# A change to a kernel

A Trainium2 kernel in raw Bass. Each change is traced through the code before it is run; then its result is given, and at the end why.

## The inputs

From the reference program:

~~~python
D_MODEL = 1024
BATCH = 1
SEQ = 1024
DEPTH = 1
DEC_BATCH = 8
DEC_SEQ = 4
PAST_LEN = 2048
PAGE_SIZE = 128
D_MIX = D_MODEL
D_A = D_MIX // 2
D_B = D_MIX - D_A
H_A = 4
DV_A = D_A // H_A
DK_A = DV_A // 2
H_B = 4
DH_B = D_B // H_B
CONV_W = 4
CHUNK = 64
Q_BLOCK = 128
PLE_DIM = 256
EPS = 1e-6
D_IN = 4 * D_A + 3 * D_B
SPLITS = [D_A, 2 * D_A, 3 * D_A, 4 * D_A, 4 * D_A + D_B, 4 * D_A + 2 * D_B]
kernel_name = "hymba_diffattn_mlstm_step"
~~~

The reference program's inputs, by name, type and shape:

~~~text
x_prompt: float32 [1, 1024, 1024]
x_sample: float32 [8, 4, 1024]
cache_k: float32 [1, 160, 128, 4, 128]
cache_v: float32 [1, 160, 128, 4, 128]
state_conv: float32 [1, 8, 3, 512]
state_C: float32 [1, 8, 4, 128, 128]
state_n: float32 [1, 8, 4, 128]
state_m: float32 [1, 8, 4]
page_table: int32 [8, 16]
p_prompt: float32 [1, 1, 1024, 256]
p_sample: float32 [1, 8, 4, 256]
norm_pre_g: float32 [1, 1024]
norm_post_g: float32 [1, 1024]
w_in: float32 [1, 1024, 3584]
lam_q1: float32 [1, 64]
lam_k1: float32 [1, 64]
lam_q2: float32 [1, 64]
lam_k2: float32 [1, 64]
attn_norm_g: float32 [1, 512]
conv_w: float32 [1, 4, 512]
conv_b: float32 [1, 512]
w_q_b: float32 [1, 4, 128, 128]
w_k_b: float32 [1, 4, 128, 128]
w_v_b: float32 [1, 4, 128, 128]
w_if: float32 [1, 1536, 8]
b_if: float32 [1, 8]
mlstm_norm_g: float32 [1, 512]
mlstm_skip: float32 [1, 512]
w_out: float32 [1, 1024, 1024]
ple_w: float32 [1, 256, 1024]
ple_gate_w: float32 [1, 1024, 1024]
ple_norm_g: float32 [1, 1024]
~~~

## The kernel

This version passes the check below. Parts that the changes do not touch are left out, as marked.

~~~python
import concourse.bass as bass
from concourse import mybir
from contextlib import ExitStack
F32 = mybir.dt.float32
F32R = mybir.dt.float32r
I32 = mybir.dt.int32
BF16 = mybir.dt.bfloat16
ALU = mybir.AluOpType
ACT = mybir.ActivationFunctionType
AX = mybir.AxisListType
P = 128
D = 1024
H = 4
DH = 128
SEQ = 1024
NSEQ, STEPS = 8, 4
SMP = NSEQ * STEPS
TOK = SEQ + SMP
KC = D // P
NT = 28
CH = SEQ // P
# ... lines 22 to 27 left out
PLE = 256
EPS = 1e-6
# ... lines 30 to 32 left out
KSCALE = DH ** -0.5
QSCALE = 64 ** -0.5
PARAMS = 11
QA, KA, VA, ZA, XB, OB, ZB = (4 * n for n in range(7))
HALF = SEQ // 2
FIRST = HALF + SMP
# ... lines 39 to 44 left out
XT = [(t * P, P) for t in range(CH)] + [(SEQ, SMP)]
HEAD = [0, 1, 2, 3, 8, 4, 5, 6, 7]
# ... lines 47 to 57 left out
TILES = [7, 6, 5, 4, 3, 2, 1, 0]
# ... lines 59 to 62 left out
BATCHES, PACK = 2, 4
# ... lines 64 to 83 left out
    before, now = PARTS[u - 1] if 1 <= u <= UNITS else 0, PARTS[u] if u < UNITS else 0
# ... lines 85 to 92 left out
for pos in range(POSITIONS):
# ... lines 94 to 100 left out
    elif n < len(COST):
        n = KEY_STEPS + (len(COST) - KEY_STEPS) * (pos - first + 1) // (VALUES_END - first + 1)
    elif n < STEPS_OF_DECODE and pos % 2:
        n += 1
    DECODED.append(n)
assert DECODED[-1] == STEPS_OF_DECODE
VALUES_BEFORE = [sum(VALUE_STEP[m] < DECODED[CH + PHASES * u] for m in range(KEY_STEPS)) for u in range(UNITS)]
KORDER = [0, 1, 2, 3, 4, 6, 7, 5]
def at(u, phase):
    return CH + PHASES * u + phase
# ... lines 111 to 117 stand in the diff
    return 0 if i in (4, 6) else 7
def back_bank(i):
    return 1 if 4 <= i < CH - 1 else 6
def back_unit(i):
# ... lines 122 to 132 left out
def program(nc, io):
    ctx = ExitStack()
    with ctx:
# ... lines 136 to 139 left out
        ps = ctx.enter_context(nc.psum_tensor("ps", [P, 8, 512], F32))
        ident = sb("ident", [P, P])
# ... lines 142 to 144 left out
        place_pack = sb("place_pack", [P, BATCHES, P])
        mask_pack = sb("mask_pack", [P, 48])
        small = sb("small", [P, 160])
        sumsq, rstd, mhalf = small[:, 0:9], small[:, 16:25], small[:, 32:33]
# ... lines 149 to 168 left out
        def tok(tile, t0, n, rows=slice(0, P)):
            if t0 >= SEQ:
                return U0[rows, tile, HALF + t0 - SEQ:HALF + t0 - SEQ + n]
            return U0[rows, tile, t0:t0 + n] if t0 < HALF else U1[rows, tile, t0 - HALF:t0 - HALF + n]
        u1_end = (nc.sbuf_base + 31) // 32 * 32
        u1_base = u1_end - NT * HALF * 4
        u0_base = u1_base - NT * FIRST * 4
        top = [u1_end]
        def place(name, shape, dt=F32, offset=None):
            size = 2 if dt == BF16 else 4
            for n in shape[1:]:
                size *= n
            size = (size + 31) // 32 * 32
            if offset is None:
                offset = top[0]
                top[0] += size
            return nc.alloc_sbuf_tensor_at(name, shape, dt, offset=offset)
        Caug = place("Caug", [P, H, DH + 1])
        GT = place("GT", [P, P])
        base = top[0]
# ... lines 189 to 249 left out
        on = place("on", [P, 2, 512])
# ... lines 251 to 253 left out
        S = [None, place("S1", [P, PAST + SMP])]
# ... lines 255 to 263 left out
        weights_in = top[0]
        Kr = place("Kr", [P, GROUPS, 512])
        S[0] = place("S0", [P, PAST + SMP])
        kTs = place("kTs", [P, 2, H, GP * PAGE])
        assert top[0] <= base + 2 * KC * (FIRST + HALF) * 4, top[0]
        top[0] = base + 2 * KC * (FIRST + HALF) * 4
        rest_of_tail = top[0]
        Vr = place("Vr", [P, GROUPS, 512])
        q8 = place("q8", [P, NSEQ, H, 32])
        assert top[0] <= nc.sbuf_usable_end, top[0]
        top[0] = u0_base + XB * FIRST * 4
        vtok = place("vtok", [P, CH, 512])
        AO = place("AO", [P, BATCHES, DH])
        assert top[0] <= u0_base + ZB * FIRST * 4
        pp = place("pp", [P, 2, 2, SEQ], offset=u1_base + XB * HALF * 4)
        ktok = place("ktok", [P, CH, 512], offset=u1_base + XB * HALF * 4)
# ... lines 280 to 287 stand in the diff
        prow = place("prow", [P, PLE])
        pTt = place("pTt", [P, 2, P])
        plew = place("plew", [P, 2, D])
        assert top[0] <= nc.sbuf_usable_end, top[0]
        r0 = place("r0", [P, NT, FIRST], F32R, offset=u0_base)
        r1 = place("r1", [P, NT, HALF], F32R, offset=u1_base)
        def rtok(tile, t0, n):
            if t0 >= SEQ:
                return r0[:, tile, HALF + t0 - SEQ:HALF + t0 - SEQ + n]
            return r0[:, tile, t0:t0 + n] if t0 < HALF else r1[:, tile, t0 - HALF:t0 - HALF + n]
        rows = [place(f"rows{n}", [P, D], offset=u0_base + VA * FIRST * 4 + n * D * 4) for n in range(2)]
# ... lines 299 to 308 left out
        wgate_k = [wgate[k // half_k][:, k % half_k, :] for k in range(KC)]
        wgate_lo_k = [wgate_lo[k // half_k][:, k % half_k, :] for k in range(KC)]
        names = """masks_ready gpre_in sumsq_ready rstd_ready h_ready hT_ready hhi_ready hlo_ready whi_ready wlo_ready
# ... lines 312 to 319 left out
            row_min pexp w_done wT_ready wT_stored pv_ready psq prs on_ready onT_ready a_done wgate_in
            y_ready y_x prow_T prow_stored pw_ready x1T_ready gate_ready gate_sig t_done out_ready
            params_in out_sample out_state mean_ready w_step soft_step hist_in row_sq row_rs
# ... lines 323 to 333 stand in the diff
            for n, name in enumerate(steps.split()):
                signal[name], done[name] = (steps_done, 1), (steps_done, n + 1)
        x_in = [sem("x_in0"), sem("x_in1")]
# ... lines 337 to 342 left out
        row_in = [sem(f"row_in{n}") for n in range(3)]
        row_out = [sem(f"row_out{n}") for n in range(3)]
        pr_in = sem("pr_in")
# ... lines 346 to 356 left out
        def _(sp):
            def put(name, out, in_, **more):
                sp.dma_start(out, in_, **more).then_inc(s[name], 16)
            sp.dma_start(gpre, io["norm_pre_g"][0:1, :].broadcast_to([P, D])).then_inc(s["gpre_in"], 16)
            xs = io["x_sample"].rearrange("b t d -> (b t) d")
            def load_x(o):
                t0, n = XT[HEAD[o]]
                src = io["x_prompt"][0, t0:t0 + n, :] if HEAD[o] < CH else xs
                if o >= 2:
                    sp.wait_ge(s["h_ready"], o - 1)
                sp.dma_start(xrow[0:n, o % 2, :], src).then_inc(x_in[o % 2], 16)
# ... lines 368 to 383 left out
            for n, name in enumerate(("lam_q1", "lam_k1", "lam_q2", "lam_k2")):
                sp.dma_start(lamv[:, 64 * n:64 * n + 64], io[name][0:1, :].broadcast_to([P, 64])).then_inc(s["params_in"], 16)
# ... lines 386 to 396 left out
            sp.wait_ge(*done["lam_ready"])
# ... lines 398 to 408 left out
            sp.wait_ge(*done["s_nout"])
# ... lines 410 to 414 left out
            sp.wait_ge(*done["wg_stored"])
# ... lines 416 to 453 left out
            for pos in range(POSITIONS):
# ... lines 455 to 465 left out
                if turn_at == 0:
                    sp.wait_ge(*done["krow_stored"])
                    put("out_sample", io["k_sample"][0].rearrange("b t h d -> (b t) (h d)"), kS[:, :])
                if turn_at == 1:
                    sp.wait_ge(*done["vrow_stored"])
                    put("out_sample", io["v_sample"][0].rearrange("b t h d -> (b t) (h d)"), vS[:, :])
                if turn_at == 2:
                    sp.wait_ge(*done["last3_stored"])
                    put("out_sample", io["conv_prompt"][0, 0], xbP[:, :])
                if 3 <= turn_at < 3 + NSEQ:
                    b = turn_at - 3
                    sp.wait_ge(*done["xbrow_stored"])
                    put("out_sample", io["conv_sample"][0, b], xbS[STEPS * b + 1:STEPS * b + STEPS, :])
                if turn_at == 12:
                    sp.wait_ge(*done["state_stored"])
# ... lines 481 to 484 left out
                if turn_at == 14:
                    put("out_state", io["m_prompt"][0, 0].rearrange("(h o) -> h o", o=1), mcol[:, CH:CH + 1])
# ... lines 487 to 491 left out
                    sp.wait_ge(s["v_used"], VALUES_BEFORE[u])
                    sp.dma_start(wout[:, 2 * n:2 * n + 2, :], out_w[:, 2 * n:2 * n + 2, :]).then_inc(wout_in[n], 16)
            sp.wait_ge(s["vt_ready"], CH)
# ... lines 495 to 514 stand in the diff
            sp.wait_ge(*done["as_done"])
            gate_w = io["ple_gate_w"][0].rearrange("(k p) n -> p k n", p=P)
            for n in range(2):
# ... lines 518 to 532 stand in the diff
            sp.wait_ge(s["out_state"], 48)
            for n in range(2):
# ... lines 535 to 541 stand in the diff
            nc.gpsimd.memset(ones[:, :], 1.0).then_inc(s["zero_ready"], 1)
            nc.gpsimd.memset(mhalf, -0.5).then_inc(s["zero_ready"], 1)
            nc.gpsimd.memset(eps, EPS).then_inc(s["zero_ready"], 1)
            pool.wait_ge(s["zero_ready"], 4)
            nc.gpsimd.affine_select(out=ident[:, :], in_=ident[:, :], compare_op=ALU.not_equal, fill=1.0, base=0,
                                    pattern=[[-1, P]], channel_multiplier=1).then_inc(*signal["ident_ready"])
            def root(mean, out, wait, count, done):
                rows, cols = out.shape
                pool.wait_ge(*wait)
                nc.gpsimd.tensor_tensor(out, mean, eps[0:rows, :].broadcast_to([rows, cols]), ALU.add
                                        ).then_inc(s["mean_ready"], 1)
                pool.wait_ge(s["mean_ready"], count)
                nc.gpsimd.tensor_tensor(out, out, mhalf[0:rows, :].broadcast_to([rows, cols]), ALU.pow
                                        ).then_inc(*(s[done], 1) if done in s else signal[done])
# ... lines 556 to 559 left out
            nc.gpsimd.memset(place_pack[:, :, :], 0.0).then_inc(s["zero_ready"], 1)
# ... lines 561 to 563 left out
            nc.gpsimd.iota(iot[:, 0:1], pattern=[[0, 1]], base=0, channel_multiplier=1).then_inc(s["iota_ready"], 1)
            nc.gpsimd.iota(iot[:, 4:8], pattern=[[1, STEPS]], base=1, channel_multiplier=0).then_inc(s["iota_ready"], 1)
            nc.gpsimd.iota(iot[:, 8:12], pattern=[[8, PACK]], base=0, channel_multiplier=0).then_inc(s["iota_ready"], 1)
# ... lines 567 to 569 left out
            def own_columns(b, m):
                own = place_pack[:, b, :].rearrange("p (h s) -> p h s", h=H)[:, :, 16 * b:16 * b + 16]
                own = own.rearrange("p h (j t) -> p h j t", j=PACK)
# ... lines 573 to 582 left out
            nc.gpsimd.affine_select(out=seqmask, in_=seqmask, compare_op=ALU.is_ge, fill=0.0,
                                    base=STEPS - 1, pattern=[[STEPS, NSEQ]], channel_multiplier=-1
# ... lines 585 to 589 left out
            nc.gpsimd.affine_select(out=map_scale[:, 0:1], in_=map_scale[:, 0:1], compare_op=ALU.is_ge, fill=0.0,
                                    base=63, pattern=[[0, 1]], channel_multiplier=-1).then_inc(s["masks_ready"], 1)
            nc.gpsimd.affine_select(out=map_scale[:, 1:2], in_=map_scale[:, 1:2], compare_op=ALU.is_ge, fill=0.0,
                                    base=-64, pattern=[[0, 1]], channel_multiplier=1).then_inc(s["masks_ready"], 1)
# ... lines 594 to 596 left out
            pool.wait_ge(*done["lam_ready"])
# ... lines 598 to 607 left out
            def chunk(i):
                hf, t0 = divmod(i, H)
# ... lines 610 to 626 left out
            for m in range(2):
                for j in range(PACK):
                    own = q8[:, :, :, 8 * j + 4 * m:8 * j + 4 * m + 4].rearrange("p (b j) h t -> p b j h t", b=BATCHES)
                    nc.gpsimd.tensor_scalar(own[:, :, j, :, :], new_q[:, :, j, :, :], map_scale[:, m:m + 1], 0.0,
                                            ALU.mult, ALU.add).then_inc(s["q8_ready"], 1)
            pool.wait_ge(s["bo_done"], CH)
            pool.wait_ge(s["C_done"], CH)
            pool.wait_ge(*done["xbrow_ready"])
            nc.gpsimd.memset(mask_w[:, :], 0.0).then_inc(*signal["mask_w_zero"])
            pool.wait_ge(*done["mask_w_zero"])
            nc.gpsimd.affine_select(out=mask_w[:, PART - P:PART], in_=mask_w[:, PART - P:PART], compare_op=ALU.is_ge,
                                    fill=NEG, base=0, pattern=[[-1, P]], channel_multiplier=1
                                    ).then_inc(*signal["mask_w_ready"])
# ... lines 640 to 652 left out
            def heads_root(i):
# ... lines 654 to 659 left out
                nc.gpsimd.tensor_tensor(d2, d2, sq, ALU.add).then_inc(s["den_sq"], 1)
                pool.wait_ge(s["den_sq"], 2 * i + 2)
                nc.gpsimd.tensor_tensor(rs, d2, mhalf.broadcast_to([P, H]), ALU.pow).then_inc(s["prs"], 1)
            for pos in range(POSITIONS):
# ... lines 664 to 666 left out
                for n in range(DECODED[pos - 1] if pos else 0, DECODED[pos]):
                    q = FIRST_VALUES.index(n) if n in FIRST_VALUES else VALUES_AT.get(n - 1, KEY_STEPS) + 4
                    if q < VALUES_BY_SP:
                        value_pages(q)
# ... lines 671 to 679 stand in the diff
                hf, first = h_cols(HEAD[o])
                n = XT[HEAD[o]][1]
                act.wait_ge(s["hT_ready"], o + 1)
                for b in range(2):
# ... lines 684 to 687 left out
            def square_x(o):
                t, n = HEAD[o], XT[HEAD[o]][1]
# ... lines 690 to 692 left out
                nc.scalar.activation(square[0:n, :], xrow[0:n, o % 2, :], ACT.Square, scale=D ** -0.5,
                                     accum_out=sumsq[0:n, t:t + 1]).then_inc(s["sumsq_ready"], 1)
# ... lines 695 to 699 left out
            def evict(e):
# ... lines 701 to 704 left out
                if e == 2 * NT:
                    act.wait_ge(*done["s_bo"])
# ... lines 707 to 733 left out
            def copy(out, in_, name, fn=ACT.Copy, **more):
                nc.scalar.activation(out, in_, fn, **more).then_inc(*(s[name], 1) if name in s else signal[name])
# ... lines 736 to 802 left out
            for h in range(H):
                last = nc.scalar.activation(E[0:SMP, h, 0:DH], nd[0:SMP, h, 0:DH], ACT.Square, scale=DH ** -0.5,
                                            accum_out=ss4[0:SMP, h:h + 1])
# ... lines 806 to 869 left out
            act.wait_ge(*done["state_ready"])
            for b in range(2):
                last = nc.scalar.activation(Caug[:, 2 * b:2 * b + 2, :].rearrange("p h d -> p (h d)"), ps[:, 6 + b, 0:258], ACT.Copy,
                                            scale=KSCALE)
            last.then_inc(*signal["state_stored"])
            act.wait_ge(*done["krow_ready"])
            copy(kS[:, :], ps[0:SMP, 4, :], "krow_stored")
            act.wait_ge(*done["vrow_ready"])
            copy(vS[:, :], ps[0:SMP, 5, :], "vrow_stored")
            act.wait_ge(*done["xbrow_ready"])
            copy(xbS[:, :], ps[0:SMP, 6, :], "xbrow_stored")
            act.wait_ge(*done["last3_ready"])
# ... lines 882 to 892 left out
            def decode(n):
# ... lines 894 to 905 left out
                if n == MERGE_STEP:
                    act.wait_ge(*done["as_T_ready"])
                    nc.scalar.activation(AO[:, 0, :], ps[:, 2, 0:P], ACT.Square, scale=DH ** -0.5, accum_out=ss4[:, 0:1]
                                         ).then_inc(*signal["as_norm"])
                if n == MERGE_STEP + 1:
                    act.wait_ge(*done["as_hrs"])
# ... lines 912 to 920 left out
            def head_exp(u):
                i = u // H
                n, slot = (tile_of(u) + 1) * P, u % (2 * H)
                for m in range(2):
                    act.wait_ge(s["row_min"], 2 * PARTS_BEFORE[u + 1] - 1 + m)
                    row = pp[:, u % 2, m, 0:n]
                    if u >= 2 * H and m == 0:
                        act.wait_ge(s["prs"], i - 1)
                    nc.scalar.activation(row, row, ACT.Exp, bias=st[:, slot, m:m + 1], scale=-1.0,
                                         accum_out=st[:, slot, 2 + m:3 + m]).then_inc(s["pexp"], 1)
# ... lines 931 to 936 left out
            def heads_square(i):
# ... lines 938 to 942 left out
                for h in range(H):
                    nc.scalar.activation(on[:, i % 2, h * P:(h + 1) * P], ps[:, pv_bank(i), h * P:(h + 1) * P], ACT.Square,
                                         scale=(DH * EPS) ** -0.5, accum_out=si[:, i % 2, h:h + 1]).then_inc(s["psq"], 1)
            def attend(u, phase):
# ... lines 947 to 952 left out
                if phase == 2 and u >= 5 and u % H == 1:
                    heads_square(u // H - 1)
                if phase == 2 and two(u):
# ... lines 956 to 965 stand in the diff
                k = KORDER[n]
                act.wait_ge(wout_in[k // 2], 16)
                if n == 0:
# ... lines 969 to 974 left out
                copy(wh_k[k][:, :], wout[:, k, :], "w_hi", scale=ag[:, k:k + 1] if k < H else 1.0)
            for pos in range(POSITIONS):
# ... lines 977 to 980 left out
                if pos in (at(28, 1), at(28, 3)):
                    cat_part((pos - at(28, 1)) // 2)
                if pos in WH_AT:
                    wh_part(WH_AT[pos])
                for n in range(DECODED[pos - 1] if pos else 0, DECODED[pos]):
                    decode(n)
            def x1_part(j):
# ... lines 988 to 1030 stand in the diff
            def store_lo(o):
                hf, first = h_cols(HEAD[o])
                n = XT[HEAD[o]][1]
                dve.wait_ge(s["hhi_ready"], o + 1)
# ... lines 1035 to 1039 left out
            def scale_x(o):
                t, n = HEAD[o], XT[HEAD[o]][1]
# ... lines 1042 to 1084 left out
            nc.vector.tensor_scalar(row_4, lam, 1.0, -0.25, ALU.add, ALU.mult).then_inc(s["lam_sum"], 1)
            dve.wait_ge(s["lam_sum"], 9)
            nc.vector.tensor_scalar(sign, iof[:, 2:3], row_4, 1.0, ALU.mult, ALU.add).then_inc(s["lam_sum"], 1)
# ... lines 1088 to 1090 left out
            nc.vector.scalar_tensor_tensor(out=own_row, in0=rowmask, scalar=iof[:, 1:2], in1=rowmask, op0=ALU.mult,
                                           op1=ALU.add).then_inc(s["lam_sum"], 1)
# ... lines 1093 to 1097 left out
            last.then_inc(*signal["lam_ready"])
# ... lines 1099 to 1103 left out
            nc.vector.tensor_copy(wvT[:, :, :], ps[:, 4, :].rearrange("p (h t) -> p h t", h=H)).then_inc(*signal["wvT_stored"])
# ... lines 1105 to 1110 left out
            last.then_inc(*signal["wg_stored"])
            fill()
            dve.wait_ge(s["u_stored"], 8)
            nc.vector.tensor_copy(xpad[:, :, :, 3:7], tok(slice(XB, XB + H), SEQ, SMP).rearrange("p h (b t) -> p h b t", t=STEPS)
                                  ).then_inc(*signal["xpad_new"])
            dve.wait_ge(*done["hist_stored"])
            dve.wait_ge(*done["xpad_new"])
# ... lines 1118 to 1273 left out
            nc.vector.tensor_tensor(z, z, boS[:, :].rearrange("p (h t) -> p h t", h=H), ALU.mult).then_inc(*signal["s_bo"])
# ... lines 1275 to 1418 left out
            def own_values(b):
                dve.wait_ge(s["v_used"], IN_BATCH * (b + 1))
                dve.wait_ge(s["coef_ready"], b + 1)
                for j in range(PACK):
                    out, own = ps[:, 3, j * DH:(j + 1) * DH], coef[:, PACK * b + j:PACK * b + j + 1]
# ... lines 1424 to 1453 left out
            def head_rows(u, c):
# ... lines 1455 to 1462 left out
                for m in range(2):
# ... lines 1464 to 1467 left out
                    if not last:
                        nc.vector.tensor_scalar(pp[:, u % 2, m, first:first + k], score_part(m, k), -QSCALE, -LOWEST,
                                                ALU.mult, ALU.min, accum_out=least).then_inc(s["row_min"], 1)
# ... lines 1471 to 1475 left out
            def head_weights(u):
# ... lines 1477 to 1483 left out
                nc.vector.scalar_tensor_tensor(out=pp[:, u % 2, 0, 0:n], in0=pp[:, u % 2, 1, 0:n], scalar=ratio,
                                               in1=pp[:, u % 2, 0, 0:n], op0=ALU.mult, op1=ALU.add).then_inc(s["w_done"], 1)
# ... lines 1486 to 1491 left out
            def heads_gate(i):
# ... lines 1493 to 1495 left out
                nc.vector.tensor_tensor(z, z, ps[:, back_bank(i), :].rearrange("p (h t) -> p h t", h=H), ALU.mult
                                        ).then_inc(s["a_done"], 1)
# ... lines 1498 to 1516 left out
            def cat_rest(j):
                t0, n = OT[j]
# ... lines 1519 to 1523 left out
            def weight_rest(n, w, lo, before, scale=None):
                k = KORDER[n]
                dve.wait_ge(s["w_hi"], before + n + 1)
                if scale is not None and k < H:
                    nc.vector.scalar_tensor_tensor(out=lo[k], in0=w[k], scalar=scale[:, k:k + 1],
                                                   in1=wh_k[k][:, :].bitcast(F32), op0=ALU.mult, op1=ALU.subtract
                                                   ).then_inc(s["w_lo"], 1)
                else:
                    low(lo[k], w[k], wh_k[k][:, :]).then_inc(s["w_lo"], 1)
            for pos in range(POSITIONS):
                if pos < CH:
                    values_out(pos)
                else:
                    if pos == CH:
                        dve.wait_ge(*done["mask_w_ready"])
# ... lines 1539 to 1541 left out
                if pos in WL_AT:
                    weight_rest(WL_AT[pos], wout_k, wout_lo_k, 0, ag)
# ... lines 1544 to 1546 left out
            def x1_rest(j):
                t0, n = OT[j]
                dve.wait_ge(s["x1T_hi"], j + 1)
                for b in range(2):
# ... lines 1551 to 1559 stand in the diff
                    dve.wait_ge(s["y_x"], j)
                nc.vector.scalar_tensor_tensor(out=sg[0:n, :], in0=ps[0:n, b:b + 2, :].rearrange("p a b -> p (a b)"),
                                               scalar=rstd[0:n, j:j + 1], in1=gpost[0:n, :], op0=ALU.mult, op1=ALU.mult
                                               ).then_inc(s["row_step"], 1)
                dve.wait_ge(s["row_step"], j + 1)
# ... lines 1565 to 1588 stand in the diff
            def turn_h(o):
                t, n = HEAD[o], XT[HEAD[o]][1]
                pe.wait_ge(s["h_ready"], o + 1)
                if o >= 2:
                    pe.wait_ge(s["hlo_ready"], o - 1)
                for k in range(KC):
                    last = nc.tensor.transpose(ps[:, 4 + 2 * (o % 2) + k // 4, (k % 4) * P:(k % 4) * P + n],
                                               hrow[0:n, o % 2, k * P:(k + 1) * P], ident[0:n, 0:n])
                last.then_inc(s["hT_ready"], 1)
            def mm(out, lhsT, rhs, start=True, stop=True, **more):
                return nc.tensor.matmul(out, lhsT, rhs, start=start, stop=stop, **more)
# ... lines 1600 to 1604 left out
            def piece(p):
                w, part = p // 2, p % 2
# ... lines 1607 to 1620 left out
                for k in ks:
                    w_hi, w_lo = whi[:, w % 2, k, :], wlo[:, w % 3, k, :]
# ... lines 1623 to 1643 left out
            nc.tensor.transpose(ps[:, 4, 0:32], vrow[0:32, :], ident[0:32, 0:32]).then_inc(*signal["vecT_ready"])
# ... lines 1645 to 1661 left out
            pe.wait_ge(*done["wvT_stored"])
# ... lines 1663 to 1674 left out
            pe.wait_ge(*done["wg_stored"])
# ... lines 1676 to 1756 left out
            def chunk(i):
                hf, t0 = i // H, i % H * P
# ... lines 1759 to 1843 left out
            for bank, tile, t0, n, name in ((4, KA, SEQ, SMP, "krow_ready"), (5, VA, SEQ, SMP, "vrow_ready"),
                                            (6, XB, SEQ, SMP, "xbrow_ready"), (7, XB, SEQ - 3, 3, "last3_ready")):
# ... lines 1846 to 1918 left out
            def decode(n):
# ... lines 1920 to 1933 left out
                if n == MERGE_STEP + 1:
                    pe.wait_ge(*done["as_n2"])
                    turn(ps[:, 3, 0:P], AO[:, 1, :], "as_T2")
            def prompt_keys_and_values(t):
                if t < 2:
                    pe.wait_ge(*done[("krow_stored", "vrow_stored")[t]])
                    pe.wait_ge(*done[("xbrow_stored", "last3_stored")[t]])
# ... lines 1941 to 1959 left out
            def head_turn(u, c):
                first, k = part_of(u, c)
                if c == 0:
                    pe.wait_ge(s["w_done"], u + 1)
                    if u >= 5 and u % H == 1 and early(u // H - 1):
                        pe.wait_ge(s["a_done"], u // H)
# ... lines 1966 to 1982 left out
            def heads_back(i):
# ... lines 1984 to 1986 left out
                else:
                    pe.wait_ge(s["a_done"], i)
# ... lines 1989 to 2004 left out
            def by_weights(j, bank, w, fresh, name, parts=range(KC)):
                t0, n = OT[j]
                for part in parts:
                    k = KORDER[part]
                    if fresh is not None:
                        pe.wait_ge(s["w_lo"], fresh + part + 1)
                    hi = rtok(k, t0, n)
                    lo = rtok((ZA, ZB)[k // H] + k % H, t0, n)
                    w_hi, w_lo = wh_k[k][:, :], w[k]
                    for step, (rows_in, weights) in enumerate(((hi, w_hi), (hi, w_lo), (lo, w_hi))):
                        for c in range(2):
                            last = mm(ps[0:n, bank + c, :], rows_in, weights[:, c * 512:(c + 1) * 512],
                                      part == 0 and step == 0, part == KC - 1 and step == 2)
                if parts[-1] == KC - 1:
                    last.then_inc(s[name], 1)
            def project_out(j, parts=range(KC)):
                pe.wait_ge(s["cat_lo"], j + 1)
# ... lines 2022 to 2027 stand in the diff
                        pe.wait_ge(s["row_step"], j - 1)
                by_weights(j, 2 * (j % 2), wout_lo_k, 0 if j == 0 else None, "y_ready", parts)
            for pos in range(POSITIONS):
# ... lines 2031 to 2038 left out
                for n in range(DECODED[pos - 1] if pos else 0, DECODED[pos]):
                    decode(n)
                if pos in OUT_AT:
                    project_out(0, OUT_AT[pos])
# ... lines 2043 to 2089 stand in the diff
        ("v_sample", (1, NSEQ, STEPS, H, DH)), ("conv_sample", (1, NSEQ, 3, H * DH)),
        ("C_sample", (1, NSEQ, H, DH, DH)), ("n_sample", (1, NSEQ, H, DH)), ("m_sample", (1, NSEQ, H))]
def kernel(**inputs):
# ... lines 2093 to 2096 left out
    arrays, io = {}, {}
    for name, a in inputs.items():
        a = np.ascontiguousarray(a)
        arrays[f"in_{name}"] = a
        io[name] = nc.dram_tensor(f"in_{name}", a.shape, mybir.dt.from_np(a.dtype), kind="ExternalInput").ap()
    for name, shape in OUTS:
        io[name] = nc.dram_tensor(f"out_{name}", shape, F32, kind="ExternalOutput").ap()
# ... lines 2104 to 2106 left out
~~~

## The check

Each version is built for the chip and then run in the instruction-level simulator with its race detector on. The run must end, and the outputs must be finite and agree with the reference within bounds. A version can fail by a data race, a semaphore race, a deadlock, NaN or inf, wrong values, a read of memory that it has not written, or a refusal by the build. The simulator fills memory that was never written with NaN and refuses most reads of bytes that still belong to an earlier tile. The race detector takes semaphore waits and drains, with what follows from them, as order. Queue order serves between TensorE's matmuls and transposes, except in the row-tile case below; on another engine it does not order a compute instruction's write after an earlier compute instruction's read, whatever the distance. It also counts as data races, when nothing orders them, two engines on one PSUM bank and 32-partition quadrant, reads included; two matmuls from different row tiles of one tiling mode into one bank and quadrant; and two Pool instructions in which different Q7 cores both read or both write the same 16 partitions, the cores being counted from each operand's start partition. A wait on an engine's compute instruction covers its earlier compute instructions. Most reads of SBUF or PSUM bytes last written under another tensor's name are refused, padding included.

## Change 1, to the kernel above

~~~diff
--- before.py
+++ after.py
@@ -111,7 +111,11 @@
 WH_AT = {at(31, 1): 0, at(31, 3): 1, at(32, 0): 2, at(32, 3): 3, at(33, 0): 4, at(34, 0): 5, at(34, 1): 6, at(35, 2): 7}
 WL_AT = {at(31, 3): 0, at(32, 0): 1, at(32, 1): 2, at(33, 0): 3, at(33, 1): 4, at(34, 0): 5, at(34, 1): 6, at(35, 2): 7}
 OUT_AT = {at(32, 3): range(0, 2), at(33, 2): range(2, 5), at(34, 2): range(5, 7), at(35, 2): range(7, 8)}
-OT = [XT[tile] for tile in TILES] + [XT[CH]]
+OWN = 7
+OT = [XT[tile] for tile in TILES]
+OT.insert(OWN, XT[CH])
+GATED = [OWN] + [j for j in range(9) if j != OWN]
+QUARTER = D // 4
 def early(i):
     return i < CH // 2
 def pv_bank(i):
@@ -280,8 +284,12 @@
         wh_k = [place(f"wh{k}", [P, D], F32R, offset=base + (12288 + 4096 * k if k < 5 else (8192, 0, 4096)[k - 5]))
                 for k in range(KC)]
         wout = place("wout", [P, KC, D], offset=weights_in)
-        assert base + KC * D * 4 <= weights_in and weights_in + KC * D * 4 <= rest_of_tail
+        assert base + KC * D * 4 + QUARTER * 4 <= weights_in and weights_in + KC * D * 4 <= rest_of_tail
         top[0] = rest_of_tail
+        own_sg = place("own_sg", [P, QUARTER], offset=u0_base + XB * FIRST * 4 + CH * 512 * 4)
+        own_gple = place("own_gple", [P, QUARTER], offset=base + KC * D * 4)
+        own_sum, own_rstd = small[:, 122:123], small[:, 123:124]
+        same_token = place_pack[:, 0, :]
         sg = place("sg", [P, D])
         junk = place("junk", [P, D], BF16)
         gple = place("gple", [P, D])
@@ -323,11 +331,12 @@
             row_step plew_in gpost_in den_sq w_hi w_lo cat_hi cat_lo x1T_hi x1T_lo""".split()
         s = {n: sem(n) for n in names}
         once = {"pe": """vecT_ready hist_ready nT_ready weights_T folded s_q_proj s_k_proj s_v_proj s_gates s_kvtok s_sqk s_GT
-            s_AB s_inter s_intra s_obT s_nrow s_hT state_ready krow_ready vrow_ready xbrow_ready last3_ready as_T_ready as_T2""",
+            s_AB s_inter s_intra s_obT s_nrow s_hT state_ready krow_ready vrow_ready xbrow_ready last3_ready as_T_ready as_T2
+            own_gate0 own_gate1 own_gate2 own_gate3 own_gate4 own_gate5 own_gate6 own_gate7 own_mean""",
                 "act": """lam_exp vec_ready hist_stored n_stored qkT_stored wqk_stored s_q_stored s_k_stored s_vaug
-            s_E s_nd_scaled s_sq s_nout state_stored krow_stored vrow_stored xbrow_stored last3_stored as_norm as_n2""",
-                "dve": """lam_ready wvT_stored wg_stored xpad_new s_kw s_arg s_W s_nd s_hn s_bo as_done""",
-                "pool": """ident_ready s_rs mask_w_zero mask_w_ready as_hrs"""}
+            s_E s_nd_scaled s_sq s_nout state_stored krow_stored vrow_stored xbrow_stored last3_stored as_norm as_n2 own_sig own_sq""",
+                "dve": """lam_ready wvT_stored wg_stored xpad_new s_kw s_arg s_W s_nd s_hn s_bo as_done same_token own_t own_mean_out own_scaled""",
+                "pool": """ident_ready s_rs mask_w_zero mask_w_ready as_hrs own_rs"""}
         signal, done = {}, {}
         for engine, steps in once.items():
             steps_done = sem(f"{engine}_once")
@@ -495,20 +504,40 @@
             sp.wait_ge(s["v_used"], VALUES_BEFORE[28])
             put("gpost_in", gpost[:, :], io["norm_post_g"][0:1, :].broadcast_to([P, D]))
             pin = io["p_sample"][0].rearrange("b t d -> (b t) d")
-            def y_rows(q):
-                t0, n = OT[q % 9]
-                return io["y_prompt"][0, t0:t0 + n, :] if q % 9 < CH else io["y_sample"].rearrange("b t d -> (b t) d")
+            def out_of(q):
+                return q if q < 9 else GATED[q - 9]
+            def transfers(q):
+                return 4 if q == 9 else 1
+            def moved(q):
+                return 16 * sum(transfers(n) for n in range(q % 3, q + 1, 3))
+            def row_pairs(q, dram):
+                t0, n = OT[out_of(q)]
+                if q == 9:
+                    return [(rows[0][SMP * c:SMP * (c + 1), 0:QUARTER], dram[:, c * QUARTER:(c + 1) * QUARTER])
+                            for c in range(4)]
+                return [(rows[q % 3][0:n, :], dram if n == SMP else dram[t0:t0 + n, :])]
+            ys = io["y_sample"].rearrange("b t d -> (b t) d")
             def load_rows(q):
-                t0, n = OT[q % 9]
-                src = y_rows(q) if q >= 9 else io["x_prompt"][0, t0:t0 + n, :] if q < CH else xs
+                o = out_of(q)
+                own = OT[o][1] == SMP
                 if q >= 3:
-                    sp.wait_ge(row_out[q % 3], 16 * (q // 3))
-                sp.dma_start(rows[q % 3][0:n, :], src).then_inc(row_in[q % 3], 16)
-            def load_p(j):
-                t0, n = OT[j]
-                if j >= 1:
-                    sp.wait_ge(s["prow_T"], j)
-                sp.dma_start(prow[0:n, :], io["p_prompt"][0, 0, t0:t0 + n, :] if j < CH else pin).then_inc(pr_in, 16)
+                    sp.wait_ge(row_out[q % 3], moved(q - 3))
+                if q >= 9:
+                    sp.wait_ge(row_out[o % 3], moved(o))
+                    sp.wait_ge(s["x1T_ready"], min(q - 2, 9))
+                    src = ys if own else io["y_prompt"][0]
+                else:
+                    src = xs if own else io["x_prompt"][0]
+                for row, dram in row_pairs(q, src):
+                    sp.dma_start(row, dram).then_inc(row_in[q % 3], 16)
+            def store_rows(q):
+                for row, dram in row_pairs(q, ys if OT[out_of(q)][1] == SMP else io["y_prompt"][0]):
+                    sp.dma_start(dram, row).then_inc(row_out[q % 3], 16)
+            def load_p(g):
+                t0, n = OT[GATED[g]]
+                if g >= 1:
+                    sp.wait_ge(s["prow_T"], g)
+                sp.dma_start(prow[0:n, :], io["p_prompt"][0, 0, t0:t0 + n, :] if n == P else pin).then_inc(pr_in, 16)
             for q in range(3):
                 load_rows(q)
             sp.wait_ge(s["a_done"], CH)
@@ -518,15 +547,22 @@
                 put("wgate_in", wgate[n][:, :, :], gate_w[:, n * half_k:(n + 1) * half_k, :])
             put("plew_in", plew[:, :, :], io["ple_w"][0].rearrange("(k p) n -> p k n", p=P))
             put("plew_in", gple[:, :], io["ple_norm_g"][0:1, :].broadcast_to([P, D]))
+            for c in range(4):
+                put("plew_in", own_gple[SMP * c:SMP * (c + 1), :],
+                    io["ple_norm_g"][0:1, c * QUARTER:(c + 1) * QUARTER].broadcast_to([SMP, QUARTER]))
             load_p(0)
             for q in range(18):
                 if q < 9:
                     sp.wait_ge(s["y_x"], q + 1)
+                    if q == 8:
+                        load_p(1)
                 else:
-                    if q < 17:
-                        load_p(q - 8)
+                    if q == 9:
+                        load_p(2)
                     sp.wait_ge(s["out_ready"], q - 8)
-                sp.dma_start(y_rows(q), rows[q % 3][0:OT[q % 9][1], :]).then_inc(row_out[q % 3], 16)
+                store_rows(q)
+                if 9 <= q < 15:
+                    load_p(q - 6)
                 if 3 <= q + 2 < 18:
                     load_rows(q + 2)
             sp.wait_ge(s["out_sample"], 16 * (NSEQ + 6))
@@ -535,7 +571,7 @@
                 sp.wait_ge(k_out[n], 16 * CH // 2)
             sp.wait_ge(s["out_v_prompt"], 16 * CH)
             for n in range(3):
-                sp.wait_ge(row_out[n], 16 * 6)
+                sp.wait_ge(row_out[n], moved(15 + n))
         @block.gpsimd
         def _(pool):
             nc.gpsimd.memset(ident[:, :], 0.0).then_inc(s["zero_ready"], 1)
@@ -671,9 +707,13 @@
                     if n == MERGE_STEP:
                         root(ss4[:, 0:1], rs4[:, 0:1], done["as_norm"], 11 + CH, "as_hrs")
             means = 11 + CH
-            for q in range(18):
-                j, n = q % 9, OT[q % 9][1]
-                root(sumsq[0:n, j:j + 1], rstd[0:n, j:j + 1], (s["row_sq"], q + 1), means + q + 1, "row_rs")
+            for q in range(9):
+                n = OT[q][1]
+                root(sumsq[0:n, q:q + 1], rstd[0:n, q:q + 1], (s["row_sq"], q + 1), means + q + 1, "row_rs")
+            root(own_sum, own_rstd, done["own_mean_out"], means + 10, "own_rs")
+            for q in range(10, 18):
+                j = GATED[q - 9]
+                root(sumsq[:, j:j + 1], rstd[:, j:j + 1], (s["row_sq"], q), means + q + 1, "row_rs")
         @block.scalar
         def _(act):
             def store_hi(o):
@@ -956,10 +996,10 @@
                     head_exp(u)
             def cat_part(j):
                 t0, n = OT[j]
-                if j < CH:
-                    act.wait_ge(s["a_done"], j + 1)
+                if j == OWN:
+                    act.wait_ge(*done["as_done"])
                 else:
-                    act.wait_ge(*done["as_done"])
+                    act.wait_ge(s["a_done"], min(j + 1, CH))
                 nc.scalar.activation(rtok(slice(0, H), t0, n), tok(slice(ZA, ZA + H), t0, n), ACT.Copy)
                 nc.scalar.activation(rtok(slice(H, 2 * H), t0, n), tok(slice(ZB, ZB + H), t0, n), ACT.Copy).then_inc(s["cat_hi"], 1)
             def wh_part(n):
@@ -988,43 +1028,64 @@
                 t0, n = OT[j]
                 act.wait_ge(s["x1T_ready"], j + 1)
                 for b in range(2):
-                    last = nc.scalar.activation(rtok(slice(4 * b, 4 * b + 4), t0, n),
+                    last = nc.scalar.activation((tok if j == OWN else rtok)(slice(4 * b, 4 * b + 4), t0, n),
                                                 ps[:, 4 + b, :].rearrange("p (k t) -> p k t", k=4)[:, :, 0:n], ACT.Copy)
                 last.then_inc(s["x1T_hi"], 1)
-            def square_rows(q, src):
-                n = OT[q % 9][1]
-                if q >= 1:
-                    act.wait_ge(s["row_sq"], q)
+            def square_rows(j, squared, src):
+                n = OT[j][1]
+                if squared:
+                    act.wait_ge(s["row_sq"], squared)
                 nc.scalar.activation(junk[0:n, :], src, ACT.Square, scale=D ** -0.5,
-                                     accum_out=sumsq[0:n, q % 9:q % 9 + 1]).then_inc(s["row_sq"], 1)
+                                     accum_out=sumsq[0:n, j:j + 1]).then_inc(s["row_sq"], 1)
+            def p_store(g):
+                n = OT[GATED[g]][1]
+                act.wait_ge(s["prow_T"], g + 1)
+                if g >= 1:
+                    act.wait_ge(s["pw_ready"], g)
+                copy(pTt[:, :, 0:n], ps[:, 6, 0:2 * P].rearrange("p (k t) -> p k t", k=2)[:, :, 0:n], "prow_stored")
+            def gate_high(part):
+                if part == 0:
+                    act.wait_ge(s["wgate_in"], 32)
+                copy(wh_k[KORDER[part]][:, :], wgate_k[KORDER[part]], "w_hi")
             for j in range(9):
                 act.wait_ge(s["y_ready"], j + 1)
                 b = 2 * (j % 2)
-                square_rows(j, ps[0:OT[j][1], b:b + 2, :].rearrange("p a b -> p (a b)"))
-                if j + 2 < 9:
+                if j == 8:
+                    gate_high(0)
+                    p_store(0)
+                    gate_high(1)
+                square_rows(j, j, ps[0:OT[j][1], b:b + 2, :].rearrange("p a b -> p (a b)"))
+                if j + 2 < 9 and j + 2 != OWN:
                     cat_part(j + 2)
-                if j == 8:
-                    act.wait_ge(s["wgate_in"], 32)
-                    for k in KORDER:
-                        copy(wh_k[k][:, :], wgate_k[k], "w_hi")
-                x1_part(j)
-            def p_store(j):
-                n = OT[j][1]
-                act.wait_ge(s["prow_T"], j + 1)
-                if j >= 1:
-                    act.wait_ge(s["pw_ready"], j)
-                copy(pTt[:, :, 0:n], ps[:, 6, 0:2 * P].rearrange("p (k t) -> p k t", k=2)[:, :, 0:n], "prow_stored")
-            p_store(0)
-            for j in range(9):
-                n, b = OT[j][1], 2 * ((j + 1) % 2)
-                act.wait_ge(s["gate_ready"], j + 1)
-                if j >= 1:
-                    act.wait_ge(s["out_ready"], j)
-                copy(sg[0:n, :], ps[0:n, b:b + 2, :].rearrange("p a b -> p (a b)"), "gate_sig", ACT.Sigmoid)
-                if j + 1 < 9:
-                    p_store(j + 1)
-                act.wait_ge(s["t_done"], j + 1)
-                square_rows(9 + j, sg[0:n, :])
+                elif j + 2 == OWN:
+                    cat_part(OWN)
+                if j < 8:
+                    x1_part(j)
+            for part in range(2, 4):
+                gate_high(part)
+            act.wait_ge(s["pw_ready"], 1)
+            copy(own_sg[:, :], ps[:, 7, 0:QUARTER], "own_sig", ACT.Sigmoid)
+            p_store(1)
+            gate_high(4)
+            act.wait_ge(*done["own_t"])
+            nc.scalar.activation(junk[:, 0:QUARTER], own_sg[:, :], ACT.Square, scale=D ** -0.5, accum_out=own_sum
+                                 ).then_inc(*signal["own_sq"])
+            for part in range(5, KC):
+                gate_high(part)
+            for i in range(CH):
+                j, b = GATED[i + 1], 2 * ((i + 1) % 2)
+                act.wait_ge(s["gate_ready"], i + 1)
+                if i >= 1:
+                    act.wait_ge(s["out_ready"], i + 1)
+                else:
+                    act.wait_ge(s["y_x"], 9)
+                copy(sg[:, :], ps[:, b:b + 2, :].rearrange("p a b -> p (a b)"), "gate_sig", ACT.Sigmoid)
+                if i == 1:
+                    x1_part(8)
+                if i + 2 < 9:
+                    p_store(i + 2)
+                act.wait_ge(s["t_done"], i + 1)
+                square_rows(j, 9 + i, sg[:, :])
         @block.vector
         def _(dve):
             dve.wait_ge(s["gpre_in"], 16)
@@ -1551,9 +1612,19 @@
                     last = low(rtok(slice((ZA, ZB)[b], (ZA, ZB)[b] + H), t0, n), ps[:, 4 + b, :].rearrange("p (k t) -> p k t", k=4)[:, :, 0:n],
                                rtok(slice(4 * b, 4 * b + 4), t0, n))
                 last.then_inc(s["x1T_lo"], 1)
+            dve.wait_ge(*done["as_T2"])
+            for c in range(4):
+                last = nc.vector.tensor_reduce(same_token[:, SMP * c:SMP * (c + 1)],
+                                               ident[:, :].rearrange("p (q t) -> p t q", q=4), AX.X, ALU.add)
+            last.then_inc(*signal["same_token"])
+            def gate_low(part):
+                dve.wait_ge(*done[f"own_gate{part}"])
+                weight_rest(part, wgate_k, wgate_lo_k, KC)
             for j in range(9):
                 n, b = OT[j][1], 2 * (j % 2)
                 x = rows[j % 3][0:n, :]
+                if j == 8:
+                    gate_low(0)
                 dve.wait_ge(s["row_rs"], j + 1)
                 dve.wait_ge(row_in[j % 3], 16 * (j // 3 + 1))
                 if j >= 1:
@@ -1565,24 +1636,47 @@
                 nc.vector.tensor_tensor(x, x, sg[0:n, :], ALU.add).then_inc(s["y_x"], 1)
                 if j + 2 < 9:
                     cat_rest(j + 2)
-                if j == 8:
-                    for k in range(KC):
-                        weight_rest(k, wgate_k, wgate_lo_k, KC)
-                x1_rest(j)
-            for j in range(9):
-                n, q = OT[j][1], 9 + j
-                x = rows[q % 3][0:n, :]
-                dve.wait_ge(s["plew_in"], 32)
-                dve.wait_ge(s["gate_sig"], j + 1)
-                dve.wait_ge(s["pw_ready"], j + 1)
-                nc.vector.tensor_tensor(sg[0:n, :], sg[0:n, :], ps[0:n, 4:6, :].rearrange("p a b -> p (a b)"), ALU.mult
+                if j < OWN:
+                    x1_rest(j)
+            for part in range(1, 5):
+                gate_low(part)
+            dve.wait_ge(*done["own_sig"])
+            dve.wait_ge(s["pw_ready"], 1)
+            nc.vector.tensor_tensor(own_sg[:, :], own_sg[:, :], ps[:, 7, QUARTER:2 * QUARTER], ALU.mult
+                                    ).then_inc(*signal["own_t"])
+            for part in range(5, KC):
+                gate_low(part)
+            dve.wait_ge(s["plew_in"], 16 * 6)
+            def own_mean():
+                dve.wait_ge(*done["own_mean"])
+                nc.vector.tensor_copy(own_sum, ps[:, 7, 0:1]).then_inc(*signal["own_mean_out"])
+            def own_out():
+                dve.wait_ge(*done["own_rs"])
+                nc.vector.scalar_tensor_tensor(out=own_sg[:, :], in0=own_sg[:, :], scalar=own_rstd, in1=own_gple[:, :],
+                                               op0=ALU.mult, op1=ALU.mult).then_inc(*signal["own_scaled"])
+                dve.wait_ge(*done["own_scaled"])
+                dve.wait_ge(row_in[0], 16 * (3 + 4))
+                x = rows[0][:, 0:QUARTER]
+                nc.vector.tensor_tensor(x, x, own_sg[:, :], ALU.add).then_inc(s["out_ready"], 1)
+            for i in range(CH):
+                j, q = GATED[i + 1], 10 + i
+                x = rows[q % 3][:, :]
+                landed = 16 * (q // 3 + 1) + 48 * (q % 3 == 0)
+                if i == 1:
+                    x1_rest(8)
+                dve.wait_ge(s["gate_sig"], i + 1)
+                dve.wait_ge(s["pw_ready"], i + 2)
+                nc.vector.tensor_tensor(sg[:, :], sg[:, :], ps[:, 4:6, :].rearrange("p a b -> p (a b)"), ALU.mult
                                         ).then_inc(s["t_done"], 1)
-                dve.wait_ge(s["row_rs"], q + 1)
-                nc.vector.scalar_tensor_tensor(out=sg[0:n, :], in0=sg[0:n, :], scalar=rstd[0:n, j:j + 1], in1=gple[0:n, :],
+                if i == 0:
+                    own_mean()
+                    own_out()
+                dve.wait_ge(s["row_rs"], q)
+                nc.vector.scalar_tensor_tensor(out=sg[:, :], in0=sg[:, :], scalar=rstd[:, j:j + 1], in1=gple[:, :],
                                                op0=ALU.mult, op1=ALU.mult).then_inc(s["row_step"], 1)
-                dve.wait_ge(s["row_step"], q + 1)
-                dve.wait_ge(row_in[q % 3], 16 * (q // 3 + 1))
-                nc.vector.tensor_tensor(x, x, sg[0:n, :], ALU.add).then_inc(s["out_ready"], 1)
+                dve.wait_ge(s["row_step"], q)
+                dve.wait_ge(row_in[q % 3], landed)
+                nc.vector.tensor_tensor(x, x, sg[:, :], ALU.add).then_inc(s["out_ready"], 1)
         @block.tensor
         def _(pe):
             pe.wait_ge(*done["ident_ready"])
@@ -2022,6 +2116,8 @@
                 if parts[0] == 0:
                     if j == 0:
                         pe.wait_ge(s["a_done"], CH - 1)
+                    if j == 8:
+                        pe.wait_ge(s["a_done"], CH)
                     if j == 1:
                         pe.wait_ge(*done["as_done"])
                     if j >= 2:
@@ -2043,47 +2139,84 @@
             def turn_x1(j):
                 n = OT[j][1]
                 pe.wait_ge(s["y_x"], j + 1)
-                if j >= 1:
+                if j == 8:
+                    pe.wait_ge(s["t_done"], 1)
+                elif j >= 1:
                     pe.wait_ge(s["x1T_lo"], j)
                 for k in range(KC):
                     last = turn(ps[:, 4 + k // 4, (k % 4) * P:(k % 4) * P + n], rows[j % 3][0:n, k * P:(k + 1) * P])
                 last.then_inc(s["x1T_ready"], 1)
-            def turn_p(j):
-                n = OT[j][1]
-                pe.wait_ge(pr_in, 16 * (j + 1))
-                if j >= 1:
-                    pe.wait_ge(s["prow_stored"], j)
+            def turn_p(g):
+                n = OT[GATED[g]][1]
+                pe.wait_ge(pr_in, 16 * (g + 1))
+                if g >= 1:
+                    pe.wait_ge(s["prow_stored"], g)
                 for k in range(2):
                     last = turn(ps[:, 6, k * P:k * P + n], prow[0:n, k * P:(k + 1) * P])
                 last.then_inc(s["prow_T"], 1)
-            def gate(j):
-                pe.wait_ge(s["x1T_lo"], j + 1)
-                if j < 2:
-                    pe.wait_ge(s["row_step"], 8 + j)
+            def own_gate():
+                pe.wait_ge(s["x1T_hi"], OWN + 1)
+                pe.wait_ge(s["wgate_in"], 32)
+                for part in range(KC):
+                    k = KORDER[part]
+                    for c in range(4):
+                        last = mm(ps[SMP * c:SMP * (c + 1), 7, 0:QUARTER], tok(k, SEQ, SMP),
+                                  wgate_k[k][:, c * QUARTER:(c + 1) * QUARTER], part == 0, part == KC - 1)
+                    last.then_inc(*signal[f"own_gate{part}"])
+            def own_embed():
+                pe.wait_ge(s["prow_stored"], 1)
+                pe.wait_ge(s["plew_in"], 16 * 6)
+                for k in range(2):
+                    for c in range(4):
+                        last = mm(ps[SMP * c:SMP * (c + 1), 7, QUARTER:2 * QUARTER], pTt[:, k, 0:SMP],
+                                  plew[:, k, c * QUARTER:(c + 1) * QUARTER], k == 0, k == 1)
+                last.then_inc(s["pw_ready"], 1)
+            def own_mean():
+                pe.wait_ge(*done["own_sq"])
+                pe.wait_ge(*done["same_token"])
+                mm(ps[:, 7, 0:1], same_token, own_sum).then_inc(*signal["own_mean"])
+            def gate(i):
+                j = GATED[i + 1]
+                pe.wait_ge(s["x1T_lo"], i + 1)
+                if i < 2:
+                    pe.wait_ge(s["row_step"], 8 + i)
                 else:
-                    pe.wait_ge(s["gate_sig"], j - 1)
-                by_weights(j, 2 * ((j + 1) % 2), wgate_lo_k, KC if j == 0 else None, "gate_ready")
-            def embed(j):
-                n = OT[j][1]
-                pe.wait_ge(s["prow_stored"], j + 1)
-                pe.wait_ge(s["plew_in"], 32)
-                if j == 0:
-                    pe.wait_ge(s["x1T_lo"], 9)
+                    pe.wait_ge(s["gate_sig"], i - 1)
+                by_weights(j, 2 * ((i + 1) % 2), wgate_lo_k, KC if i == 0 else None, "gate_ready")
+            def embed(i):
+                pe.wait_ge(s["prow_stored"], i + 2)
+                if i == 0:
+                    pe.wait_ge(s["x1T_hi"], OWN + 1)
+                elif i == 1:
+                    pe.wait_ge(s["x1T_lo"], CH)
                 else:
-                    pe.wait_ge(s["t_done"], j)
+                    pe.wait_ge(s["t_done"], i)
                 for k in range(2):
                     for c in range(2):
-                        last = mm(ps[0:n, 4 + c, :], pTt[:, k, 0:n], plew[:, k, c * 512:(c + 1) * 512], k == 0, k == 1)
+                        last = mm(ps[:, 4 + c, :], pTt[:, k, :], plew[:, k, c * 512:(c + 1) * 512], k == 0, k == 1)
                 last.then_inc(s["pw_ready"], 1)
             pe.wait_ge(s["row_min"], 2 * PARTS_BEFORE[UNITS])
-            for j in range(9):
-                if j + 1 < 9:
-                    project_out(j + 1)
+            for j in range(7):
+                project_out(j + 1)
                 turn_x1(j)
-            for j in range(9):
-                turn_p(j)
-                gate(j)
-                embed(j)
+            project_out(8, range(0, KC // 2))
+            turn_x1(OWN)
+            project_out(8, range(KC // 2, KC))
+            turn_p(0)
+            own_gate()
+            own_embed()
+            turn_p(1)
+            embed(0)
+            gate(0)
+            turn_p(2)
+            own_mean()
+            gate(1)
+            turn_x1(8)
+            embed(1)
+            for i in range(2, CH):
+                turn_p(i + 1)
+                gate(i)
+                embed(i)
 OUTS = [("y_prompt", (1, SEQ, D)), ("y_sample", (NSEQ, STEPS, D)), ("k_prompt", (1, 1, SEQ, H, DH)),
         ("v_prompt", (1, 1, SEQ, H, DH)), ("conv_prompt", (1, 1, 3, H * DH)), ("C_prompt", (1, 1, H, DH, DH)),
         ("n_prompt", (1, 1, H, DH)), ("m_prompt", (1, 1, H)), ("k_sample", (1, NSEQ, STEPS, H, DH)),
~~~

### Trace

1. Hunks in order.
 - OT becomes tiles 7..1, the sample tile at index 7 (`OWN`), then tile 0 at index 8. GATED = [7,0,1,2,3,4,5,6,8], QUARTER = 256.
 - `own_sg`, `own_gple`, `own_sum`/`own_rstd` (small 122, 123) and `same_token` (place_pack[:,0,:]) are added, and an assert grows by 1024 B.
 - New once names appear on four engines.
 - SP: row loads and stores run in GATED order for q >= 9. q = 9 uses four transfers into rows[0]. `plew_in` reaches 96.
 - Pool: nine roots, `own_rs`, then eight roots.
 - ACT: `cat_part`, `x1_part` into U0 for OWN, `gate_high`, `own_sig`, `own_sq`, and a second loop over eight tiles.
 - DVE: `same_token`, `gate_low`, `own_t`, the own mean and output, `x1_rest(8)` delayed.
 - PE: `project_out(8)` split, bank 7 for the sample gate and embedding, `own_mean`, and a new order.

2. Space. `own_sg` is at XB of U0 plus CH*512*4 = 16384 B. XB to ZB is 8*544*4 = 17408 B, so `own_sg` (1024 B) ends exactly at ZB and covers AO. AO is last read by PE at `as_T2`. `own_sg` is first written after `pw_ready` 1, a later PE increment, so those bytes are dead. `own_gple` starts at base+32768, where the wh pieces end (12288+4096*5 = 32768). Since weights_in+32768 <= base+67584, the gap is at most 2048 B; 1024 B is needed. The exact weights_in, the placement of wgate and the other uses of small 122 and 123 are left out. `own_gple` is written after SP has waited `a_done` 8 and `as_done`, so attention and decode scratch there has been used up.

3. Once counters follow program order? PE: `as_T2`, `own_gate0`..`own_gate7`, `own_mean`. ACT: `as_n2`, `own_sig`, `own_sq`. DVE: `as_done`, `same_token`, `own_t`, `own_mean_out`, `own_scaled`. Pool: `as_hrs`, `own_rs`. Each list matches the emission order, so the values name the right steps.

4. Row semaphores. row_in[0] gets q = 0,3,6 → 48, then q = 9 adds 64 → 112. `dve.wait_ge(row_in[0], 16 * (3 + 4))` is 112. q = 12 gives `landed` = 16*5+48 = 128, correct; q = 15 gives 144. row_out[0]: moved(6)=48, moved(9)=112, moved(15)=144. Others: moved(7)=48, moved(10)=64. The DMA page warns that when two DMAs in flight share one semaphore, the later one's early completions can fill a lower count; 112 is the full sum with all four.

5. Row overwrites. Does load 9 overwrite rows[0] before PE has turned output 6? It waits `x1T_ready` min(7,9)=7, which is turn_x1(6). Load 10 into rows[1] waits 8 (OWN), and load 11 into rows[2] waits 9. For q < 9 the order comes from `y_x`: load 8 follows `y_x` 7, which follows x1_rest(5), whose `x1T_hi` 6 follows the transpose. DRAM: q = 9 reads y_sample after row_out[1] >= 48, the store at q = 7. q = 17 reads tile 0 after row_out[2] >= 48.

6. cat order. `cat_part(8)` waits `a_done` min(9,8)=8 and `cat_part(7)` waits `as_done`. The branch pair at j+2 calls cat for both 7 and 8. `project_out(8)` waits `cat_lo` 9, supplied at j = 6 on ACT and DVE. Its first half sets start at part 0; its second half stops and increments `y_ready`. The transposes between them go to banks 4 and 5, while the open groups are in banks 0 and 1.

7. x1 of the sample. ACT writes U0 columns through `tok`, and `own_gate` reads `tok(k, SEQ, SMP)`: same name, fp32. The former r0 data there was read by project_out(7), and ACT has waited `y_ready` 8. Banks 4/5: turn_x1(7) waits `x1T_lo` 7, embed(0) waits `x1T_hi` 8, turn_x1(8) waits `t_done` 1, embed(1) waits `x1T_lo` 8, which covers ACT's read through `x1T_hi` 9. embed(2) waits `t_done` 2.

8. Bank 7. The output slices start at partitions 0, 32, 64 and 96, with K = 128, M = 32 and N = 256. The TensorE page takes the column tile from the output partition, and all four use the same rows, so no two row tiles meet. The PSUM page says first_mm clears bits per bank and quadrant: part 0 clears one quadrant for each c. `own_embed` clears them again only after all eight gate parts are complete, and clearing leaves data. ACT reads columns 0:256 after `pw_ready` 1. DVE reads 256:512 only after `own_sig`, so the two readers do not collide. `own_mean` writes column 0 after `own_sq`, which follows `own_t`. DVE reads it after `own_mean`.

9. Arithmetic. The ident rearrangement summed over q gives 1 where p%32 == t, and four copies fill the columns. The matmul therefore sums the four partials of a token on every one of its partitions. The square scale is D**-0.5, so the partials add to the full mean. M = 128 gives all partitions a value. Could PE still read place_pack when DVE overwrites it? DVE waits `as_T2`, the last decode transpose, which covers earlier PE reads.

10. Weights. ACT `gate_high(0)` writes wh after `y_ready` 9, so projection has finished. DVE `gate_low(part)` waits `own_gate{part}` and `w_hi` 8+part+1, so even if the low part shares bytes with wgate, both the fp32 matmul and ACT have read them. KORDER is used in all three. gate(0) waits `w_lo` 9..16.

11. Deadlock? DVE j = 8 waits `own_gate0` and `w_hi` 9. PE reaches `own_gate` after turn_p(0), which needs only `pr_in` 16. ACT at j = 8 does gate_high(0), p_store(0) (`prow_T` 1), gate_high(1), square 8. Then `y_x` 9 releases SP: load_p(1), store 8, load 10. PE turn_p(1) has `pr_in` 32 and `prow_stored` 1. ACT: high 2 and 3, `own_sig`, p_store(1), high 4, wait `own_t`. DVE needs high up to 4, then `own_sig`: supplied. High 5..7 follow `own_sq`. gate(0) completes.

12. Next trips. ACT i = 0 p_store(2) needs `prow_T` 3 (after gate(0)), with load_p(2) at SP q = 9 issued before `out_ready` 1. DVE i = 0 sets `t_done` 1, then `own_mean`, whose PE part waits only `own_sq` and `same_token`. Load 11 waits `x1T_ready` 9; turn_x1(8) follows gate(1) and needs no row load. ACT i = 1 does x1_part(8) before p_store(3); turn_p(3) follows embed(1), which needs `x1T_lo` 8 from the head of DVE i = 1. load_p(3) was issued at q = 9. Middle, i = 4: p_store(6) needs load_p(6) at q = 12, which waits `out_ready` 4, already waited by ACT (5). Last, i = 7: turn_p(8) uses load_p(8) from q = 14; gate(7) waits `x1T_lo` 8. No cycle.

13. Remaining counts and scratch. `pw_ready` is 1 for own and i+2 for embed(i), matching DVE and p_store. `row_sq` and `row_rs` go 9 then 10..17, with Pool waiting q and DVE waiting q. `mean_ready` goes means+9, +10, +11. junk: `own_sq` follows `own_t`, which follows DVE's `row_rs` 9 and thus square 8. The next square waits `t_done` 1, which follows `gate_sig` 1, a later ACT instruction than `own_sq`. sg: the first sigmoid waits `y_x` 9, later ones `out_ready` i+1. gate(0) has banks 2/3 after `row_step` 8; gate(1) banks 0/1 after 9.

14. No fault appears in the printed lines. What remains rests on left-out placements: small 122/123, the grown assert and the wgate offsets. The riskiest new access is the in-turn rewriting of wgate while PE multiplies it in fp32; `dve.wait_ge(*done[f"own_gate{part}"])` closes it. The forecast is that the version passes.

Verdict before the run: it passes the check (chance of passing: 84 in 100).

### Result

The version passed the check. It also gave the right result on a Trainium2 chip.

## Why change 1 passed

A near version failed with a data race:

~~~text
RaceCondition: Single-core race (core 0)
READ(rows2_149) without proper synchronization with prior op WRITE(rows2_149) that updates row_in2 to 64, but this READ only waited on row_in2 >= 48. The prior op is SDMA packets on HWDGE queue of SP (qSPDynamicHW) engines 0,1,2,3,4,5,6,7,8,9,10,11,12,13,14,15 (#351 on engine 0).
Prior Instruction I-3150 :  SP DMACopy wait:S[row_out1]>=16 out=[dt.float32@rows2_149_set:[[1024, 128], [1, 1024]]] in=[dt.float32@out_y_prompt_set+786432:[[1024, 128], [1, 1024]]] queue=qSPDynamicHW mode=Copy oob_is_err=True cce_op=AluOpType.bypass single_packet=False ant_dge_precooked=True  update:S[row_in2]+=16
[cut]
~~~

From that version to this one:

~~~diff
--- before.py
+++ after.py
@@ -525,4 +525,5 @@
                 if q >= 9:
                     sp.wait_ge(row_out[o % 3], moved(o))
+                    sp.wait_ge(s["x1T_ready"], min(q - 2, 9))
                     src = ys if own else io["y_prompt"][0]
                 else:
@@ -557,8 +558,10 @@
                         load_p(1)
                 else:
-                    if q < 16:
-                        load_p(q - 7)
+                    if q == 9:
+                        load_p(2)
                     sp.wait_ge(s["out_ready"], q - 8)
                 store_rows(q)
+                if 9 <= q < 15:
+                    load_p(q - 6)
                 if 3 <= q + 2 < 18:
                     load_rows(q + 2)
~~~

The tightest place is the reuse of `rows[2]`. Tile 0 is now output 8. Its transposes in `turn_x1(8)` read `rows[8 % 3]`, and they run only after `gate(1)`, in the gate phase. Load q = 11 refills the same buffer in the SP pass q = 9.

The store wait `row_out[2] >= moved(8)` = 48 shows only that the DMA out of the buffer has finished. It says nothing about TensorE. The new line `sp.wait_ge(s["x1T_ready"], min(q - 2, 9))` gives 9 for q = 11, the increment of `turn_x1(8)`. For q = 9 and 10 it gives 7 and 8, the previous users of `rows[0]` and `rows[1]`.

The near version lacked that line. Its message names a DMA that brings `row_in2` to 64, the fourth load of the buffer (q = 2, 5, 8, 11). Source offset 786432 is row 768, tile 6, which is `OT[GATED[2]]`. Its wait `row_out1 >= 16` is `moved(1)`. The cut message does not name the reader. It is likely `turn_x1(8)`, which knows `row_in2 >= 48` through `y_x` 9.

The rule is the checker's, met in the code: a refill must be ordered after every earlier compute reader, by a wait or an explicit drain, or by what follows from them. The wait makes no cycle, because `turn_x1(8)` needs only `y_x` 9, `t_done` 1 and earlier TensorE work. The moved `load_p` calls keep `prow` loads ahead of the row load that now waits.

The trace in hindsight. The forecast was right. Step 5 decided it, with "load 11 into rows[2] waits 9"; step 12 added that `turn_x1(8)` "needs no row load", which excludes a cycle. The recount agrees: `row_in[0]` 48, 112, 128, 144; `moved(15)` 144; gap for `own_gple` at most 2048 B.

Step 14 ranked the rewriting of wgate as the riskiest access, while the near run broke at `rows[2]`. That ranking, like the use of small 122 and 123 and the place of weights_in in step 2, rested on left-out lines. The pass settles these doubts for the checker, and the right result on the chip supports the values there.

To carry over. When a reordering delays one reader of a rotating buffer, check that the DMA refilling it waits on that reader as well as on the store out of it, and that the reader does not itself depend on the refill or on anything queued behind it.
